# A change to a kernel

A Trainium2 kernel in Tile for eight cores. Each change is traced through the code before it is run; then its result is given, and at the end why.

## The inputs

From the reference program:

~~~python
D_MODEL = 1024
BATCH = 1
SEQ = 256
DEPTH = 2
N_HEADS = 8
HEAD_DIM = D_MODEL // N_HEADS
ROT_DIM = HEAD_DIM // 4
ROPE_THETA = 500000.0
D_FF = ((8 * D_MODEL // 3 + 255) // 256) * 256
MOBA_BLOCK = 256
MOBA_TOPK = 3
MOBA_Q_CHUNK = 64
SB_Q_BLOCK = 128
N_A_LAYERS = DEPTH // 2
N_B_LAYERS = DEPTH - N_A_LAYERS
DEEPNORM_ALPHA = (2.0 * DEPTH) ** 0.25
DEEPNORM_BETA = (8.0 * DEPTH) ** -0.25
LN_EPS = 1e-5
N_SUB = 3
NEG_INF = -1e30
kernel_name = 'yoco_moba_stickbreak_macaron_deepnorm_adaln'
_drawn_inputs = setup_float32
def setup_float32(seed: int = 0) -> dict:
    key = jax.random.key(0)
    ks = jax.random.split(key, 14)
    d, f = D_MODEL, D_FF
    nrm = jax.random.normal
    return {
        'x': nrm(ks[0], (BATCH, SEQ, d), jnp.float32),
        'c': nrm(ks[1], (BATCH, d), jnp.float32),
        'w_ada': nrm(ks[2], (DEPTH, d, 3 * N_SUB * d), jnp.float32) * (0.1 * d ** -0.5),
        'b_ada': nrm(ks[3], (DEPTH, 3 * N_SUB * d), jnp.float32) * 0.01,
        'ln_g': 1.0 + 0.02 * nrm(ks[4], (DEPTH, N_SUB, d), jnp.float32),
        'ln_b': 0.02 * nrm(ks[5], (DEPTH, N_SUB, d), jnp.float32),
        'w_ffn_in': nrm(ks[6], (DEPTH, 2, d, 2 * f), jnp.float32) * d ** -0.5,
        'w_ffn_out': nrm(ks[7], (DEPTH, 2, f, d), jnp.float32) * (f ** -0.5 * DEEPNORM_BETA),
        'w_qkv_a': nrm(ks[8], (N_A_LAYERS, d, 3 * d), jnp.float32) * d ** -0.5,
        'w_q_b': nrm(ks[9], (N_B_LAYERS, d, d), jnp.float32) * d ** -0.5,
        'w_kv_ada': nrm(ks[10], (d, 2 * d), jnp.float32) * (0.1 * d ** -0.5),
        'b_kv_ada': nrm(ks[11], (2 * d,), jnp.float32) * 0.01,
        'w_kv_b': nrm(ks[12], (d, 2 * d), jnp.float32) * d ** -0.5,
        'w_o': nrm(ks[13], (DEPTH, d, d), jnp.float32) * (d ** -0.5 * DEEPNORM_BETA),
    }
def setup_float32(seed=0):
    import zlib
    import numpy as np
    out = dict(_drawn_inputs(seed))
    spreads = {}
    factors = {'b_ada': 8.0, 'b_kv_ada': 8.0}
    for name, (base, spread) in spreads.items():
        noise = np.random.default_rng([zlib.crc32(name.encode()), seed]).standard_normal(out[name].shape)
        drawn = base * np.exp(spread * noise) if base else spread * noise
        out[name] = __import__('jax').numpy.asarray(drawn.astype(out[name].dtype))
    for name, factor in factors.items():
        out[name] = (out[name] * factor).astype(out[name].dtype)
    return out
def setup_inputs():
    return {k: jnp.asarray(v).astype(jnp.bfloat16) for k, v in setup_float32(0).items()}
~~~

## The kernel

This version passes the check below. Parts that the changes do not touch are left out, as marked.

~~~python
import numpy as np
import ml_dtypes
import concourse.bass as bass
import concourse.tile as tile
from concourse import mybir
BF = mybir.dt.bfloat16
F32 = mybir.dt.float32
I32 = mybir.dt.int32
ACT = mybir.ActivationFunctionType
ALU = mybir.AluOpType
AX = mybir.AxisListType
D = 1024
FF = 2816
FS = FF // 8
# ... lines 15 to 19 left out
def input_shard_spec():
    return {
        "c": (None, C8),
        "w_ada": (None, C8, None),
        "w_ffn_out": (None, None, C8, None),
        "w_q_b": (None, None, C8),
        "w_kv_ada": (C8, None),
        "w_o": (None, C8, None),
    }
def _tables():
    half = 16
    inv = np.power(500000.0, -np.arange(half, dtype=np.float64) * 2.0 / 32)
    ang = (np.arange(256, dtype=np.float32)[:, None] * inv.astype(np.float32)[None, :]).astype(np.float64)
    cos, sin = np.cos(ang), np.sin(ang)
    f = np.zeros((128, 384), np.float32)
    f[:, 0:128] = np.eye(128)
# ... lines 36 to 43 left out
    q = np.arange(128)[:, None]
    k = np.arange(128)[None, :]
    b = np.zeros((128, 384), np.float32)
    b[:, 0:128] = np.eye(128)
    b[:, 128:256] = np.where(k <= q, 0.0, -1e30)
    b[:, 256:384] = np.where(k < q, 0.0, -1e30)
    oh = np.zeros((8, 128, 8), np.float32)
# ... lines 51 to 53 left out
class Plan:
    def __init__(self):
# ... lines 56 to 58 left out
        self.cur = None
        self.gap = 0.0
    def add(self, gen, at=None, prio=0.0):
        st = [gen, self.cur[1] if at is None and self.cur else (at or 0.0), None, prio]
        st[2] = next(gen, None)
        if st[2] is not None:
            self.streams.append(st)
    def mark(self, name):
        self.marks[name] = self.cur[1]
    def run(self):
        while self.streams:
            best = None
            for st in self.streams:
                req = st[2]
                while isinstance(req, str) and req in self.marks:
                    st[1] = max(st[1], self.marks[req])
                    self.cur = st
                    req = st[2] = next(st[0], None)
                if req is None or isinstance(req, str):
                    continue
                start = max(st[1], self.free.get(req[0], 0.0))
                key = start + st[3]
                if best is None or key < best[0]:
                    best = (key, start, st)
            self.streams = [st for st in self.streams if st[2] is not None]
            if best is None:
                assert not self.streams, "streams wait for marks that are never set"
                return
            _, start, st = best
            eng, dur, lat = st[2]
            self.gap = start - self.free.get(eng, 0.0)
# ... lines 90 to 92 left out
    def emit(self, st, start):
        self.cur = st
        st[2] = next(st[0], None)
def kernel(tc, ins, outs):
    nc = tc.nc
    G8 = [list(range(8))]
# ... lines 99 to 102 left out
    pid = nc.sync.partition_id()
    x, out = ins["x"], outs[0]
    with (
        tc.sbuf_pool(name="const", bufs=1) as cp,
        tc.sbuf_pool(name="recv", bufs=1) as rp,
# ... lines 108 to 113 left out
    ):
# ... lines 115 to 118 left out
        ada0 = cp.tile([128, 11264], BF, name="ada0", tag="ada")
        adaA = ada0[:, 0:2048]
        xin = cp.tile([128, 2, 1024], BF, name="xin")
# ... lines 122 to 124 left out
        vec2 = cp.tile([96, 128], BF, name="vec2")
        win = [cp.tile([128, 8, 2, FS], BF, name=f"win{i}", tag=f"win{i}") for i in range(3)]
        wout = [cp.tile([128, 3, 1024], BF, name=f"wout{i}", tag=f"wout{i}") for i in range(3)]
        wqkv = cp.tile([128, 8, 3, 128], BF, name="wqkv")
# ... lines 129 to 187 stand in the diff
        nc.vector.memset(onesf[:], 1.0)
        cols = cp.tile([128, 2], BF, name="cols")
        nc.vector.memset(cols[:, 0:1], 1.0)
        nc.vector.memset(cols[:, 1:2], 1024.0)
        steps = cp.tile([128, 2], F32, name="steps")
        nc.vector.memset(steps[:, 0:1], 0.0)
        nc.vector.memset(steps[:, 1:2], D * D * EPS / 8)
        yrecv = [[rp.tile([128, 8, 128], BF, name=f"yr{n}_{h}") for h in range(2)] for n in range(2)] * 3
# ... lines 196 to 204 stand in the diff
                cc.remote_dma_broadcast_einops(dst[:], src, remote_sem=s, repeat="R p f -> S p R f")
                cc.wait_inc(s, 16, acquire=[dst[:]])
            def a2a(dst, src):
                s = next(sems)
                cc.remote_dma_broadcast_einops(dst[:], src, remote_sem=s, rearrange="R p S f -> S p R f")
                cc.wait_inc(s, 16, acquire=[dst[:]])
            plan = Plan()
            PE, VE, SE, PL = "pe", "ve", "se", "pl"
            L = 0.15
            junk_mm = cp.tile([128, 512], BF, name="junk_mm")
            nc.gpsimd.memset(junk_mm[:], 0.0)
            def fill(dst, n):
# ... lines 217 to 223 stand in the diff
            cond = cp.tile([128, 1], BF, name="cond")
            mod0 = cp.tile([128, 72], F32, name="mod0")
            mod1 = cp.tile([128, 88], F32, name="mod1")
            vT = [cp.tile([128, n], F32, name=f"vT{i}") for i, n in enumerate((72, 88, 96))]
            lng, lnb = vT[2][:, 0:48], vT[2][:, 48:96]
            vT1x = cp.tile([128, 88], F32, name="vT1x")
# ... lines 230 to 232 left out
            def ada_mm(pieces, i):
                nb = sum(n for _, n in pieces)
                pa = pbg.tile([128, nb], F32, name="pa", tag="bg")
                o = 0
                for t, n in pieces:
                    for b in range(n):
                        nc.tensor.matmul(pa[:, o : o + 1], t[:, b * 128 : (b + 1) * 128], cond[:], start=True, stop=True)
                        o += 1
                return pa, nb
            def ada_send(pa, nb, i):
                sa = cp.tile([128, nb], F32, name=f"sa{i}")
                nc.vector.tensor_copy(sa[:], pa[:])
                gather(mrecv[i], sa[:])
            def ada_sum(dst, i):
                nc.vector.tensor_reduce(dst, mrecv[i][:].rearrange("p r b -> p b r"), axis=AX.X, op=ALU.add)
            def vec_T(i, t, n):
                pt = pbg.tile([128, n], BF, name="pvt", tag="bg")
                nc.tensor.transpose(pt[:], t[:], ctab[0:n, 0:n])
                return pt
            nc.scalar.activation(ct[:], cvec[:], ACT.Tanh, scale=0.5)
            nc.vector.tensor_scalar(ct[:], ct[:], 1.0, 0.5, op0=ALU.add, op1=ALU.mult)
            nc.vector.tensor_tensor(cond[:], ct[:], cvec[:], op=ALU.mult)
            pw = pmm.tile([128, 512], F32, name="pw", tag="mm")
            fill(pw[:], 4)
            pa, nb = ada_mm([(adaA, 16)], 0)
            ada_send(pa, nb, 0)
            pt = vec_T(0, vec0, 72)
            nc.vector.tensor_copy(vT[0][:], pt[:])
            xT = [cp.tile([128, 8, 128], BF, name=f"xT{h}") for h in range(2)]
            for h in range(2):
                pt = pmm.tile([128, 8, 128], BF, name="pxt", tag="mm")
# ... lines 264 to 270 stand in the diff
            for h in range(2):
                for k in range(8):
                    if k % 2 == 0:
                        nc.vector.tensor_scalar(
                            h0[h][:, k, :], xT[h][:, k, :], mod0[:, 8 + k : 9 + k], mod0[:, k : k + 1], op0=ALU.mult, op1=ALU.add
                        )
                    elif k in (1, 5, 7):
                        nc.scalar.activation(
                            h0[h][:, k, :], xT[h][:, k, :], ACT.Identity, bias=mod0[:, k : k + 1], scale=mod0[:, 8 + k : 9 + k]
                        )
                    else:
                        nc.gpsimd.tensor_scalar(
                            h0[h][:, k, :], xT[h][:, k, :], mod0[:, 8 + k : 9 + k], mod0[:, k : k + 1], op0=ALU.mult, op1=ALU.add
                        )
            plan.free = {PE: 9.5, VE: 10.5, SE: 10.5, PL: 5.0}
            def pick(src, r):
                junk = wp.tile([128, 8], F32, name="junk")
                nc.vector.scalar_tensor_tensor(junk[:], src, 1.0, oh[:], op0=ALU.mult, op1=ALU.mult, accum_out=r)
# ... lines 289 to 294 stand in the diff
            def vec(name):
                return cp.tile([128, 1], F32, name=name)
            def norm_mod(tag, ln, shift, scale):
                g = cp.tile([128, 8], F32, name=f"G{tag}")
                bb = cp.tile([128, 8], F32, name=f"B{tag}")
                gb = cp.tile([128, 8, 2], BF, name=f"GB{tag}")
                nc.vector.scalar_tensor_tensor(g[:], scale, 1.0, lng[:, ln * 8 : ln * 8 + 8], op0=ALU.add, op1=ALU.mult)
                nc.vector.scalar_tensor_tensor(bb[:], scale, 1.0, lnb[:, ln * 8 : ln * 8 + 8], op0=ALU.add, op1=ALU.mult)
                Go[tag] = vec(f"Go{tag}")
                GB[tag] = gb
                yield VE, 0.2, L
                pick(g[:], Go[tag][:])
                nc.vector.tensor_add(bb[:], bb[:], shift)
                nc.vector.tensor_scalar_mul(gb[:, :, 0], g[:], -1.0 / D)
                nc.vector.tensor_scalar_mul(gb[:, :, 1], bb[:], 1.0 / (16 * D))
            def prep(n):
# ... lines 311 to 315 left out
                nc.vector.tensor_scalar(gt[:], modv(gl, gj), 1.0, w, op0=ALU.add, op1=ALU.mult)
                if n < 6:
                    l, j = (0, 3 * n) if n < 3 else (1, 3 * (n - 3))
                    yield from norm_mod(n, m, modv(l, j), modv(l, j + 1))
                gate[m] = vec(f"gate{m}")
                pick(gt[:], gate[m][:])
                if n < 6:
# ... lines 323 to 326 left out
                    yield VE, 0.3, L
                    nc.vector.tensor_mul(gG[m][:], gate[m][:], Go[n][:])
                    nc.vector.tensor_scalar_mul(ga[:], ga[:], ALPHA)
                    nc.vector.tensor_scalar_mul(ba[:], ba[:], ALPHA)
# ... lines 331 to 336 stand in the diff
                for p in pieces:
                    n = p[0].shape[-1]
                    yield PE, 8 * n / 2400 + 0.03, L
                    pc = pbg.tile([2, n], F32, name="pc", tag="bg")
                    for k in range(8):
                        nc.tensor.matmul(pc[:], GB[tag][:, k, :], p[k], start=k == 0, stop=k == 7)
                    yield SE, 0.4, L
                    nc.scalar.copy(r[:, o : o + n], pc[:])
                    o += n
                fix[tag] = r
                plan.mark(f"fix{tag}")
            def rsqrt(v):
                y = wp.tile([128, 1], I32, name="rq_y", bufs=4)
                yield VE, 0.07, L
                nc.vector.tensor_scalar(y[:], v[:].bitcast(I32), -0.5, MAGIC, op0=ALU.mult, op1=ALU.add)
# ... lines 352 to 354 left out
                nc.vector.scalar_tensor_tensor(a[:], y0, y0, v[:], op0=ALU.mult, op1=ALU.mult)
                b = wp.tile([128, 1], F32, name="rq_b", bufs=4)
                yield VE, 0.07, L
                nc.vector.scalar_tensor_tensor(b[:], a[:], 10 / 3, a[:], op0=ALU.subtract, op1=ALU.mult)
                r = wp.tile([128, 1], F32, name="rq_r", bufs=4)
                yield VE, 0.07, L
                nc.vector.scalar_tensor_tensor(r[:], b[:], 5.0, y0, op0=ALU.add, op1=ALU.mult)
                return r[:]
            def stats(n, h):
                s = wp.tile([128, 2], F32, name="st_s", bufs=3)
                yield VE, 0.25, L
                nc.vector.tensor_reduce(s[:], srecv[n - 1][h][:].rearrange("p r f -> p f r"), axis=AX.X, op=ALU.add)
                v = wp.tile([128, 1], F32, name="st_v", bufs=3)
                ms = wp.tile([128, 2], BF, name="st_ms", bufs=3)
                nc.vector.scalar_tensor_tensor(v[:], s[:, 0:1], s[:, 0:1], s[:, 1:2], op0=ALU.mult, op1=ALU.subtract, reverse1=True)
                nc.vector.tensor_copy(ms[:, 0:1], s[:, 0:1])
                yc = yield from rsqrt(v)
                sc = cp.tile([128, 4], F32, name=f"sc{n}_{h}")
                yield VE, 0.45, L
                nc.vector.scalar_tensor_tensor(ms[:, 1:2], v[:], 6.0, yc, op0=ALU.mult, op1=ALU.mult)
                nc.vector.tensor_scalar_mul(sc[:, 0:1], yc, D * 3 / 16)
                nc.vector.scalar_tensor_tensor(sc[:, 1:2], yc, D * D * 9 / 128, yc, op0=ALU.mult, op1=ALU.mult)
                nc.vector.tensor_scalar_mul(sc[:, 2:3], yc, D * 3 / 8)
                nc.vector.scalar_tensor_tensor(sc[:, 3:4], yc, 3 / 8, s[:, 0:1], op0=ALU.mult, op1=ALU.mult)
                yield PE, 0.06, L
                pm = ptr.tile([2, 128], BF, name="pm", tag="tr")
                nc.tensor.transpose(pm[:], ms[:], ident)
                mr = cp.tile([2, 128], BF, name=f"mr{n}_{h}")
                yield VE, 0.13, L
                nc.vector.tensor_copy(mr[:], pm[:])
                sc_all[n, h], mr_all[n, h] = sc, mr
                plan.mark(f"st{n}_{h}")
            def next_res(n, h):
                sc = sc_all[n, h]
                dg = wp.tile([128, 2, 128], F32, name="dg")
                yield SE, 0.6, L
                nc.scalar.activation(dg[:, 0, :], identf, ACT.Copy, scale=sc[:, 2:3])
                nc.scalar.activation(dg[:, 1, :], identf, ACT.Copy, scale=sc[:, 3:4])
                yield PE, 0.45, L
# ... lines 394 to 401 left out
                yield SE, 0.3, L
                nc.scalar.activation(t[:], a[:], ACT.Identity, scale=lnab[n][0][:], bias=lnab[n][1][:])
                t_all[n, h] = t
                if n < 5:
                    yield f"prep{n + 1}"
                    yield SE, 0.3, L
                    tg = wp.tile([128, 128], F32, name="tg", bufs=3)
                    nc.scalar.activation(tg[:], t[:], ACT.Copy, scale=Go[n + 1][:])
                    tg_all[n, h] = tg
                plan.mark(f"t{n}_{h}")
            def evac(n, h, po, scale):
                ys = wp.tile([128, 8, 128], BF, name="ysend", bufs=3)
# ... lines 414 to 430 stand in the diff
                yield VE, 0.26, L
                nc.vector.scalar_tensor_tensor(z[:], pz[:, 0:128], gate[n][:], t_all[n, h][:], op0=ALU.mult, op1=ALU.add)
                zz = wp.tile([128, 2, 128], BF, name="zz")
                yield SE, 0.4, L
                nc.scalar.copy(zz[:, 0, :], z[:])
                nc.scalar.activation(zz[:, 1, :], z[:], ACT.Square)
                yield PE, 0.06, L
                for j in range(2):
# ... lines 439 to 447 stand in the diff
                yield from next_res(n + 1, h)
            def send_k(h, z):
                zk = wp.tile([128, 128], BF, name="zk")
                yield SE, 0.3, L
                nc.scalar.activation(zk[:], z[:], ACT.Copy, scale=Go["k"][:])
                yield PL, 0.05, 2.2
                gather(krecv[h], zk[:])
                plan.mark(f"zk{h}")
            def finish(n, h):
                yield f"t{n}_{h}"
                yield f"prep{n + 1}"
                yield PE, 0.45, L
                pz = psm.tile([128, 130], F32, name="pz", tag="sm")
                fill_gap(pz[:, 0:128], 0.06)
                for r in range(8):
                    nc.tensor.matmul(pz[:, 0:128], yrecv[n][h][:, r, :], ident, start=r == 0, stop=r == 7)
                zg = wp.tile([128, 128], BF, name="zg")
# ... lines 465 to 471 stand in the diff
                pg = pmm.tile([128, FS], F32, name="pg", tag="mm")
                pu = pmm.tile([128, FS], F32, name="pu", tag="mm")
                fill_gap(pg[:], 0.2)
                for k in range(4):
                    nc.tensor.matmul(pg[:], src[:, k, :], wi[:, k, 0, :], start=k == 0, stop=False)
                    nc.tensor.matmul(pu[:], src[:, k, :], wi[:, k, 1, :], start=k == 0, stop=False)
                yield PE, 1.18, 0.0
                for k in range(4, 8):
                    nc.tensor.matmul(pg[:], src[:, k, :], wi[:, k, 0, :], start=False, stop=n == 0 and k == 7)
                    nc.tensor.matmul(pu[:], src[:, k, :], wi[:, k, 1, :], start=False, stop=n == 0 and k == 7)
                hr = r2 = 0.5
                if n > 0:
                    yield f"fix{n}"
                    yield f"st{n}_{h}"
                    hr, r2 = sc_all[n, h][:, 0:1], sc_all[n, h][:, 1:2]
                    yield PE, 0.3, L
                    nc.tensor.matmul(pg[:], mr_all[n, h][:], fix[n][:, 0:FS], start=False, stop=True)
                    nc.tensor.matmul(pu[:], mr_all[n, h][:], fix[n][:, FS : 2 * FS], start=False, stop=True)
                th = wp.tile([128, FS], F32, name="th")
                yield SE, 0.35, L
                nc.scalar.activation(th[:], pg[:], ACT.Tanh, scale=hr)
                q1 = wp.tile([128, FS], F32, name="q1")
                yield VE, 0.44, L
                nc.vector.scalar_tensor_tensor(q1[:], th[:], 1.0, pg[:], op0=ALU.add, op1=ALU.mult)
                act = wp.tile([128, FS], BF, name="act")
                yield VE, 0.44, L
                nc.vector.scalar_tensor_tensor(act[:], pu[:], r2, q1[:], op0=ALU.mult, op1=ALU.mult)
                yield PE, 0.16, L
                pt = ptr.tile([128, 3, 128], BF, name="pat", tag="tr")
                for j in range(3):
                    m = min(128, FS - j * 128)
                    nc.tensor.transpose(pt[0:m, j, :], act[:, j * 128 : j * 128 + m], ident)
                aT = wp.tile([128, 3, 128], BF, name="aT")
                yield VE, 0.2, L
                nc.vector.tensor_copy(aT[:, 0:2, :], pt[:, 0:2, :])
                nc.scalar.copy(aT[0:96, 2, :], pt[0:96, 2, :])
                yield PE, 1.28, L
                po = [pmm.tile([128, 512], F32, name=f"po{i}", tag="mm") for i in range(2)]
                fill_gap(po[0][:], 0.22)
                for i in range(2):
                    for j in range(3):
                        m = min(128, FS - j * 128)
                        nc.tensor.matmul(
                            po[i][:], aT[0:m, j, :], wo_[0:m, j, i * 512 : (i + 1) * 512], start=j == 0, stop=j == 2
                        )
                plan.mark(f"out{n}_{h}")
                yield from send_y(n, h, po, None)
            kT = {}
# ... lines 520 to 525 stand in the diff
                    nc.tensor.matmul(p[:], src[:, k, :], w(k), start=k == 0, stop=False)
                yield f"fix{tag}"
                yield f"st{n}_{h}"
                yield PE, cnt / 2400, L
                nc.tensor.matmul(p[:], mr_all[n, h][:], fix[tag][:], start=False, stop=True)
                return p
            def scores(qT, l, h, mask):
                s = pmm.tile([128, 256], F32, name="psc", tag="mm")
                for j in range(h + 1):
                    o = s[:, j * 128 : (j + 1) * 128]
                    nc.tensor.matmul(o, qT, kT[l, j], start=True, stop=j != h)
                    if j == h:
                        nc.tensor.matmul(o, ident, mask, start=False, stop=True)
# ... lines 539 to 544 stand in the diff
                PT = wp.tile([128, 2, 128], BF, name="PT")
                yield VE, 0.2, L
                nc.vector.tensor_copy(PT[:, 0 : h + 1, :], pt[:])
                yield PE, 0.06 * (h + 1), L
                pot = psm.tile([128, 128], F32, name="pot", tag="sm")
# ... lines 550 to 554 left out
                yield PE, 0.43, L
                po = [pmm.tile([128, 512], F32, name=f"po{i}", tag="mm") for i in range(2)]
                for i in range(2):
                    nc.tensor.matmul(po[i][:], ot[:], wo[l][:, i * 512 : (i + 1) * 512], start=True, stop=True)
                yield from send_y(n, h, po, scale)
            def attn_a(n, h, src):
                p = yield from proj(n, h, src, lambda k: wqkv[:, k, :, :], 384, 1)
# ... lines 562 to 570 left out
                plan.free[SE] = max(plan.free[SE], plan.cur[1]) + 0.55
                yield VE, 0.5, L
                nc.scalar.activation(qk[:, :, 32:128], pv[:, :, 32:128], ACT.Copy, scale=rs)
                nc.scalar.activation(v[:], p[:, 256:384], ACT.Copy, scale=rs)
                nc.vector.scalar_tensor_tensor(ra[:], pv[:, :, 0:32], rs, tc_, op0=ALU.mult, op1=ALU.mult)
                nc.vector.scalar_tensor_tensor(rb[:, :, 0:16], pv[:, :, 16:32], rs, ts0, op0=ALU.mult, op1=ALU.mult)
                nc.vector.scalar_tensor_tensor(rb[:, :, 16:32], pv[:, :, 0:16], rs, ts1, op0=ALU.mult, op1=ALU.mult)
                yield VE, 0.15, L
                nc.vector.tensor_add(qk[:, :, 0:32], ra[:], rb[:])
                yield PE, 0.11, L
                pt = ptr.tile([128, 2, 128], BF, name="pqk", tag="tr")
                for j in range(2):
                    nc.tensor.transpose(pt[:, j, :], qk[:, j, :], ident)
                qkT = cp.tile([128, 2, 128], BF, name=f"qkT{h}")
                yield VE, 0.2, L
                nc.vector.tensor_copy(qkT[:], pt[:])
                kT[0, h] = qkT[:, 1, :]
                plan.mark(f"ka{h}")
                if h:
                    yield "ka0"
                yield PE, 0.06 * (h + 2), L
# ... lines 592 to 599 left out
                yield SE, 0.3 + 0.1 * h, L
                nc.scalar.activation(P[:, 0 : (h + 1) * 128], s, ACT.Exp, bias=mx[:], scale=SCALE, accum_out=sm[:])
                ri = wp.tile([128, 1], F32, name="ri")
                nc.vector.reciprocal(ri[:], sm[:])
                yield from att_out(n, 0, h, P, ri[:])
            def kv_b(h):
                yield f"zk{h}"
                p = yield from proj(3, h, krecv[h], lambda k: wkv[:, k, :, :], 256, "k")
                kb = wp.tile([128, 128], BF, name="kb")
                v = cp.tile([128, 128], BF, name=f"vb{h}")
                vv[1, h] = v
                yield SE, 0.5, L
                nc.scalar.activation(kb[:], p[:, 0:128], ACT.Copy, scale=sc_all[3, h][:, 2:3])
                nc.scalar.activation(v[:], p[:, 128:256], ACT.Copy, scale=sc_all[3, h][:, 2:3])
                yield PE, 0.06, L
                pt = ptr.tile([128, 128], BF, name="pkt", tag="tr")
                nc.tensor.transpose(pt[:], kb[:], ident)
                k = cp.tile([128, 128], BF, name=f"kbT{h}")
                yield SE, 0.2, L
                nc.scalar.copy(k[:], pt[:])
                kT[1, h] = k[:]
                plan.mark(f"kb{h}")
            def attn_b(n, h, src):
                p = yield from proj(n, h, src, lambda k: wq[:, k, :], 128, 4)
                qb = wp.tile([128, 128], BF, name="qb")
                yield SE, 0.25, L
                nc.scalar.activation(qb[:], p[:], ACT.Copy, scale=sc_all[n, h][:, 2:3])
                yield PE, 0.06, L
                pt = ptr.tile([128, 128], BF, name="pqt", tag="tr")
                nc.tensor.transpose(pt[:], qb[:], ident)
                qT = wp.tile([128, 128], BF, name="qbT")
                yield VE, 0.15, L
                nc.vector.tensor_copy(qT[:], pt[:])
                for j in range(h + 1):
                    yield f"kb{j}"
                yield PE, 0.06 * (h + 2), L
# ... lines 636 to 638 left out
                yield SE, 0.25 + 0.1 * h, L
                nc.scalar.activation(keep[:, 0:K], s, ACT.Tanh, scale=SCALE / 2)
                yield VE, 0.15 + 0.1 * h, L
                nc.vector.tensor_scalar(keep[:, 0:K], keep[:, 0:K], -0.5, 0.5, op0=ALU.mult, op1=ALU.add)
# ... lines 643 to 645 left out
                nc.vector.tensor_tensor_scan(
                    pr[:, 0:K][:, ::-1], keep[:, 0:K][:, ::-1], keep[:, 0:K][:, ::-1], 1.0, op0=ALU.mult, op1=ALU.bypass
# ... lines 648 to 651 left out
                yield from att_out(n, 1, h, P, None)
            def half_stream(h):
                for n in range(6):
                    src = h0[h] if n == 0 else zrecv[n - 1][h]
# ... lines 656 to 661 stand in the diff
                    else:
                        yield from attn_b(n, h, src)
                    if n < 5:
                        yield from finish(n, h)
# ... lines 666 to 676 stand in the diff
                nc.vector.tensor_add(dst, dst, bias)
            def win_pieces(w):
                return [[w[:, k, g, :] for k in range(8)] for g in range(2)]
            def flat(w):
                return [[w[:, k].rearrange("p a b -> p (a b)") for k in range(8)]]
# ... lines 682 to 742 stand in the diff
                nc.scalar.activation(dgg[:], identf, ACT.Copy, scale=gate[5][:])
                yield PE, 0.25, L
                pgb = pbg.tile([128, 128], F32, name="pgb", tag="bg")
                nc.tensor.matmul(pgb[:], onesf[:], dgg[:], start=True, stop=True)
                yield SE, 0.3, L
                nc.scalar.copy(gbc[:], pgb[:])
                plan.mark("gbc")
            gbc = cp.tile([128, 128], F32, name="gbc")
            srck = ins["w_kv_b"].rearrange("(k p) f -> p k f", p=128)
            def at(t):
                plan.cur[1] = max(plan.cur[1], t)
            def last(h):
                yield f"t5_{h}"
                yield "gbc"
                yield PE, 0.2, L
# ... lines 758 to 760 left out
                yield SE, 0.3, L
                nc.scalar.copy(tT[:], ptt[:])
                yield PE, 0.45, L
                pz = psm.tile([128, 128], F32, name="pz5", tag="sm")
                for r in range(8):
                    nc.tensor.matmul(pz[:], ident, yrecv[5][h][:, r, :], start=r == 0, stop=r == 7)
                zl = wp.tile([128, 128], F32, name="zl")
                yield VE, 0.26, L
                nc.vector.tensor_mul(zl[:], pz[:], gbc[:])
# ... lines 770 to 772 left out
                yield PL, 0.05, 2.2
# ... lines 774 to 784 left out
                nc.vector.tensor_scalar_add(v[:], mv[:, 1:2], EPS)
                yc = yield from rsqrt(v)
                rs = wp.tile([128, 1], F32, name="frs")
                nb = wp.tile([128, 1], F32, name="fnb")
# ... lines 789 to 794 stand in the diff
                    yield SE, 0.5, L
                    nc.scalar.activation(o[:, sl], zr[:, sl], ACT.Identity, bias=nb[:], scale=rs[:])
                    yield VE, 0.6, L
                    nc.vector.tensor_mul(o[:, sl], o[:, sl], gfin[:, sl])
                    nc.vector.tensor_add(o[:, sl], o[:, sl], bfin[:, sl])
                    nc.sync.dma_start(out=out[0, h * 128 : (h + 1) * 128, sl], in_=o[:, sl])
            for i in range(3):
# ... lines 802 to 806 stand in the diff
~~~

## The check

Each version is built for the chip and then run in the instruction-level simulator with its race detector on. The run must end, and the outputs must be finite and agree with the reference within bounds. A version can fail by a data race, a semaphore race, a deadlock, NaN or inf, wrong values, a read of memory that it has not written, or a refusal by the build. The simulator fills memory that was never written with NaN and refuses most reads of bytes that still belong to an earlier tile. Tile gives a tile its slot at its first write; tiles of one tag take their slots in the order in which the code first writes them, while other ready work may be reordered; a deadlock over slots is found when the kernel is built.

## Change 1, to the kernel above

~~~diff
--- before.py
+++ after.py
@@ -129,59 +129,69 @@
         wkv = cp.tile([128, 8, 2, 128], BF, name="wkv")
         wq = cp.tile([128, 8, 128], BF, name="wq")
         wo = [cp.tile([128, 1024], BF, name=f"wo{i}") for i in range(2)]
-        window = []
-        def dma(out, in_, w=3):
-            d = nc.sync.dma_start(out=out, in_=in_)
-            if len(window) >= w:
-                tc.add_manual_dep(
-                    d.ins, window[-w].ins.name,
-                    mybir.DependencyInfo(mybir.DependencyClass.Sync, mybir.DependencyReason.DATA), reason="pace loads",
-                )
-            window.append(d)
-        def load_win(i):
+        queue = []
+        def dma(out, in_, key=None):
+            queue.append((int(np.prod(out.shape)) * 2, lambda: nc.sync.dma_start(out=out, in_=in_), key))
+        def need(key):
+            while any(q[2] == key for q in queue):
+                queue.pop(0)[1]()
+        def pump(size, after=None):
+            while queue and size > 0:
+                n, go, _ = queue.pop(0)
+                d = go()
+                size -= n
+                if after is not None:
+                    tc.add_manual_dep(
+                        d.ins, after.ins.name,
+                        mybir.DependencyInfo(mybir.DependencyClass.Sync, mybir.DependencyReason.DATA), reason="pace loads",
+                    )
+                    after = None
+        def load_win(i, step=2):
             src = ins["w_ffn_in"][i // 2, i % 2].rearrange("(k p) f -> p k f", p=128)
-            for k0 in range(0, 8, 2):
+            for k0 in range(0, 8, step):
                 for gu in range(2):
-                    dma(out=win[i][:, k0 : k0 + 2, gu, :], in_=src[:, k0 : k0 + 2, bass.ds(pid * FS + gu * FF, FS)])
+                    dma(win[i][:, k0 : k0 + step, gu, :], src[:, k0 : k0 + step, bass.ds(pid * FS + gu * FF, FS)], f"win{i}")
         def load_wout(i):
             src = ins["w_ffn_out"][i // 2, i % 2]
             for j in range(3):
                 m = min(128, FS - j * 128)
-                dma(out=wout[i][0:m, j, :], in_=src[j * 128 : j * 128 + m])
-        def load_ada(dst, src, n):
-            for o in range(0, n, 768):
-                m = min(768, n - o)
-                dma(out=dst[:, o : o + m], in_=src[:, o : o + m])
+                dma(wout[i][0:m, j, :], src[j * 128 : j * 128 + m], f"wout{i}")
+        def load_ada(dst, src, n, key, step=1024):
+            for o in range(0, n, step):
+                m = min(step, n - o)
+                dma(dst[:, o : o + m], src[:, o : o + m], key)
         nc.sync.dma_start(out=cvec[:], in_=ins["c"].rearrange("a p -> p a"))
         nc.sync.dma_start(out=adaA, in_=ins["w_ada"][0, :, 0:2048])
         nc.scalar.dma_start(out=ctab[:], in_=bT[:, :])
-        nc.sync.dma_start(out=xin[:, 0], in_=x[0, 0:128, :])
-        nc.sync.dma_start(out=xin[:, 1], in_=x[0, 128:256, :])
+        nc.scalar.dma_start(out=xin[:], in_=x[0].rearrange("(h p) d -> p h d", p=128))
         nc.scalar.dma_start(out=vec0[:], in_=ins["b_ada"][0].rearrange("(r p) -> r p", p=128))
         load_win(0)
+        pump(1 << 30)
         nc.scalar.dma_start(out=vec2[0:48], in_=ins["ln_g"].rearrange("l j (c p) -> (l j c) p", p=128))
         nc.scalar.dma_start(out=vec2[48:96], in_=ins["ln_b"].rearrange("l j (c p) -> (l j c) p", p=128))
         nc.sync.dma_start(out=xown[:], in_=x[0].rearrange("(h p) d -> p h d", p=128)[:, :, bass.ds(pid * 128, 128)])
         nc.sync.dma_start(out=oh[:], in_=oT_[bass.ds(pid, 1)].rearrange("a p c -> p (a c)"))
-        load_ada(ada0[:, 2048:5120], ins["w_ada"][0, :, 2048:5120], 3072)
+        load_ada(ada0[:, 2048:5120], ins["w_ada"][0, :, 2048:5120], 3072, "ada1", 1536)
         load_wout(0)
+        pump(1 << 30)
         nc.sync.dma_start(out=ftile[:], in_=fT[:, :])
         nc.sync.dma_start(out=vec1[0:72], in_=ins["b_ada"][1].rearrange("(r p) -> r p", p=128))
         nc.sync.dma_start(out=vec1[72:88], in_=ins["b_kv_ada"].rearrange("(r p) -> r p", p=128))
         srcq = ins["w_qkv_a"][0].rearrange("(k p) f -> p k f", p=128)
         for j in range(3):
-            dma(out=wqkv[:, :, j, :], in_=srcq[:, :, bass.ds(pid * 128 + j * 1024, 128)])
-        dma(out=wo[0][:], in_=ins["w_o"][0])
-        load_ada(ada0[:, 5120:9216], ins["w_ada"][0, :, 5120:9216], 4096)
+            dma(wqkv[:, :, j, :], srcq[:, :, bass.ds(pid * 128 + j * 1024, 128)], 1)
+        load_ada(ada0[:, 5120:9216], ins["w_ada"][0, :, 5120:9216], 4096, "ada2")
+        dma(wo[0][:], ins["w_o"][0], "wo0")
         load_win(1)
         load_wout(1)
         gfin = cp.tile([128, 1024], BF, name="gfin")
         bfin = cp.tile([128, 1024], BF, name="bfin")
         def late_loads():
-            dma(out=wq[:], in_=ins["w_q_b"][0].rearrange("(k p) f -> p k f", p=128))
-            dma(out=wo[1][:], in_=ins["w_o"][1])
-            dma(out=gfin[:], in_=ins["ln_g"][1, 2:3, :].to_broadcast([128, 1024]))
-            dma(out=bfin[:], in_=ins["ln_b"][1, 2:3, :].to_broadcast([128, 1024]))
+            dma(wq[:], ins["w_q_b"][0].rearrange("(k p) f -> p k f", p=128), 4)
+            dma(wo[1][:], ins["w_o"][1], "wo1")
+        def last_loads():
+            dma(gfin[:], ins["ln_g"][1, 2:3, :].to_broadcast([128, 1024]), "fin")
+            dma(bfin[:], ins["ln_b"][1, 2:3, :].to_broadcast([128, 1024]), "fin")
         ident = ctab[:, 0:128]
         identf = ftile[:, 0:128]
         onesf = cp.tile([128, 128], F32, name="onesf")
@@ -196,9 +206,9 @@
         zrecv = [[rp.tile([128, 8, 128], BF, name=f"zr{n}_{h}") for h in range(2)] for n in range(2)] * 3
         srecv = [[rp.tile([128, 8, 2], F32, name=f"sr{n}_{h}") for h in range(2)] for n in range(5)]
         krecv = [rp.tile([128, 8, 128], BF, name=f"kr_{h}") for h in range(2)]
-        mrecv = [rp.tile([128, 8, nb], F32, name=f"mr{i}") for i, nb in enumerate((16, 24, 32, 88))]
+        mrecv = [rp.tile([128, 8, nb], F32, name=f"mr{i}") for i, nb in enumerate((16, 24, 32, 40, 48))]
         shared = [t[:] for g in (*yrecv[:2], *zrecv[:2], *srecv) for t in g] + [t[:] for t in (*krecv, *mrecv)]
-        with tc.collective(replica_groups=G8, shared_outs=shared, sems=40) as cc:
+        with tc.collective(replica_groups=G8, shared_outs=shared, sems=41) as cc:
             sems = iter(cc.sems)
             def gather(dst, src):
                 s = next(sems)
@@ -217,7 +227,7 @@
                 for _ in range(n):
                     nc.tensor.matmul(dst, junk_mm[:, 0:128], junk_mm[:, 0 : dst.shape[-1]], start=True, stop=True)
             def fill_gap(dst, per):
-                n = int((plan.gap - 0.15) / per)
+                n = int((plan.gap * 0.7 - 0.15) / per)
                 if n > 0:
                     fill(dst, min(n, 48))
             ct = cp.tile([128, 1], F32, name="ct")
@@ -264,7 +274,7 @@
                 for k in range(8):
                     nc.tensor.transpose(pt[:, k, :], xin[:, h, k * 128 : (k + 1) * 128], ident)
                 nc.scalar.copy(xT[h][:], pt[:])
-            fill(pw[:], 6)
+            fill(pw[:], 2)
             ada_sum(mod0[:, 0:16], 0)
             nc.vector.tensor_add(mod0[:, 0:16], mod0[:, 0:16], vT[0][:, 0:16])
             nc.vector.tensor_scalar_add(mod0[:, 8:16], mod0[:, 8:16], 1.0)
@@ -289,6 +299,7 @@
             def modv(l, j):
                 if l == 0:
                     return mod0[:, j * 8 : (j + 1) * 8]
+                j = j if j < 3 else j + 2
                 return mod1[:, j * 8 : (j + 1) * 8]
             Go, GB, gate, gG, lnab, fix = {}, {}, {}, {}, {}, {}
             weights = {}
@@ -331,6 +342,7 @@
                     lnab[n] = (ga, ba)
                 plan.mark(f"prep{n}")
             def col_fix(tag, pieces):
+                need(f"win{ {0: 0, 2: 1, 3: 2, 5: 3}[tag]}" if tag in (0, 2, 3, 5) else tag)
                 tot = sum(p[0].shape[-1] for p in pieces)
                 r = cp.tile([2, tot], BF, name=f"cf{tag}")
                 o = 0
@@ -414,17 +426,18 @@
                 lo, hi = (ys[:, o : o + 4, :].rearrange("p a b -> p (a b)") for o in (0, 4))
                 if scale is None:
                     nc.scalar.copy(lo, po[0][:])
-                    nc.vector.tensor_copy(hi, po[1][:])
+                    d = nc.vector.tensor_copy(hi, po[1][:])
                 else:
                     nc.scalar.activation(lo, po[0][:], ACT.Copy, scale=scale)
-                    nc.vector.tensor_scalar(hi, po[1][:], scale, None, op0=ALU.mult)
-                return ys
+                    d = nc.vector.tensor_scalar(hi, po[1][:], scale, None, op0=ALU.mult)
+                return ys, d
             def send_y(n, h, po, scale):
                 plan.free[SE] = max(plan.free[SE], plan.cur[1]) + 0.5
                 yield VE, 0.6, L
-                ys = evac(n, h, po, scale)
-                yield PL, 0.05, 2.4
+                ys, d = evac(n, h, po, scale)
+                yield PL, 0.05, 2.0
                 a2a(yrecv[n][h], ys[:])
+                pump(300_000, d)
             def side(n, h, pz):
                 z = cp.tile([128, 128], F32, name=f"z{n}_{h}")
                 z_all[n, h] = z
@@ -439,9 +452,10 @@
                     nc.tensor.matmul(pz[:, 128 + j : 129 + j], zz[:, j, :], cols[:, j : j + 1], start=True, stop=True)
                 ss = wp.tile([128, 2], F32, name="ss")
                 yield VE, 0.07, L
-                nc.vector.tensor_add(ss[:], pz[:, 128:130], steps[:])
-                yield PL, 0.05, 1.6
+                d = nc.vector.tensor_add(ss[:], pz[:, 128:130], steps[:])
+                yield PL, 0.05, 1.3
                 gather(srecv[n][h], ss[:])
+                pump((500_000, 1_300_000)[h], d)
                 if n == 2:
                     plan.add(send_k(h, z))
                 yield from stats(n + 1, h)
@@ -465,7 +479,7 @@
                 yield VE, 0.26, L
                 nc.vector.scalar_tensor_tensor(zg[:], pz[:, 0:128], gG[n][:], tg_all[n, h][:], op0=ALU.mult, op1=ALU.add)
                 plan.add(side(n, h, pz))
-                yield PL, 0.05, 2.2
+                yield PL, 0.05, 1.9
                 gather(zrecv[n][h], zg[:])
             def ffn(n, h, src, wi, wo_):
                 yield PE, 1.18, 0.0
@@ -520,6 +534,7 @@
             vv = {}
             def proj(n, h, src, w, cnt, tag):
                 yield PE, 8 * cnt / 2400 + 0.05, 0.0
+                need(tag)
                 p = pmm.tile([128, cnt], F32, name="pproj", tag="mm")
                 fill_gap(p[:], max(cnt, 64) / 2400)
                 for k in range(8):
@@ -539,6 +554,7 @@
                 return s[:, 0 : (h + 1) * 128]
             def att_out(n, l, h, P, scale):
                 yield PE, 0.06 * (h + 1), L
+                need(f"wo{l}")
                 pt = ptr.tile([128, h + 1, 128], BF, name="ptt", tag="tr")
                 for j in range(h + 1):
                     nc.tensor.transpose(pt[:, j, :], P[:, j * 128 : (j + 1) * 128], ident)
@@ -656,6 +672,8 @@
                     if n in (0, 2, 3, 5):
                         i = {0: 0, 2: 1, 3: 2, 5: 3}[n]
                         yield f"win{i}"
+                        need(f"win{i}")
+                        need(f"wout{i}")
                         yield from ffn(n, h, src, win[i], wout[i])
                     elif n == 1:
                         yield from attn_a(n, h, src)
@@ -666,11 +684,12 @@
                 yield from last(h)
             def ada_stream(i, pieces, dst, bias):
                 yield PE, 0.027 * sum(n for _, n in pieces), L
+                need(f"ada{i}")
                 pa, nb = ada_mm(pieces, i)
                 plan.mark(f"ada{i}")
                 yield VE, 0.1, L
                 ada_send(pa, nb, i)
-                yield PL, 0.05, 2.6
+                yield PL, 0.05, 2.2
                 yield VE, 0.3, L
                 ada_sum(dst, i)
                 yield VE, 0.1, L
@@ -682,61 +701,78 @@
             def until(t):
                 yield "nop", 0.0, 0.0
             def prep_stream():
-                yield VE, 0.2, L
+                yield PE, 0.65, L
+                pa, nb = ada_mm([(ada0[:, 2048:5120], 24)], 1)
+                yield VE, 0.1, L
+                ada_send(pa, nb, 1)
+                plan.cur[1] += 0.3
+                yield PE, 0.3, L
                 pt = vec_T(2, vec2, 96)
+                yield VE, 0.2, L
                 nc.vector.tensor_copy(vT[2][:], pt[:])
+                yield PE, 0.15, L
                 pt = pbg.tile([128, 2, 128], BF, name="pxo", tag="bg")
                 for h in range(2):
                     nc.tensor.transpose(pt[:, h, :], xown[:, h, :], ident)
+                yield SE, 0.4, L
                 for h in range(2):
                     t_all[0, h] = cp.tile([128, 128], F32, name=f"t0_{h}")
                     nc.scalar.activation(t_all[0, h][:], pt[:, h, :], ACT.Copy, scale=ALPHA)
-                at(13.5)
-                yield from ada_stream(1, [(ada0[:, 2048:5120], 24)], mod0[:, 16:40], vT[0][:, 16:40])
+                plan.cur[1] += 1.0
+                yield VE, 0.3, L
+                ada_sum(mod0[:, 16:40], 1)
+                yield VE, 0.1, L
+                nc.vector.tensor_add(mod0[:, 16:40], mod0[:, 16:40], vT[0][:, 16:40])
                 yield from prep(1)
                 for h in range(2):
                     yield SE, 0.3, L
                     tg_all[0, h] = cp.tile([128, 128], F32, name=f"tg0_{h}")
                     nc.scalar.activation(tg_all[0, h][:], t_all[0, h][:], ACT.Copy, scale=Go[1][:])
                     plan.mark(f"t0_{h}")
-                at(19.0)
+                at(21.0)
                 yield from col_fix(1, flat(wqkv))
-                at(23.0)
+                at(24.0)
                 yield from ada_stream(2, [(ada0[:, 5120:9216], 32)], mod0[:, 40:72], vT[0][:, 40:72])
                 ada1 = cp.tile([128, 11264], BF, name="ada1", tag="ada")
-                load_ada(ada1[:, 0:9216], ins["w_ada"][1, :, :], 9216)
-                load_ada(ada1[:, 9216:11264], ins["w_kv_ada"][:, :], 2048)
+                load_ada(ada1[:, 0:3072], ins["w_ada"][1, :, 0:3072], 3072, "ada3", 1536)
+                load_ada(ada1[:, 9216:11264], ins["w_kv_ada"][:, :], 2048, "ada3")
                 load_win(2)
                 for j in range(2):
-                    dma(out=wkv[:, :, j, :], in_=srck[:, :, bass.ds(pid * 128 + j * 1024, 128)])
+                    dma(wkv[:, :, j, :], srck[:, :, bass.ds(pid * 128 + j * 1024, 128)], "k")
                 load_wout(2)
+                load_ada(ada1[:, 3072:9216], ins["w_ada"][1, :, 3072:9216], 6144, "ada4")
                 late_loads()
                 yield VE, 0.3, L
                 pt = vec_T(1, vec1, 88)
-                nc.vector.tensor_copy(vT1x[:], pt[:])
+                nc.vector.tensor_copy(vT1x[:, 0:24], pt[:, 0:24])
+                nc.vector.tensor_copy(vT1x[:, 24:40], pt[:, 72:88])
+                nc.vector.tensor_copy(vT1x[:, 40:88], pt[:, 24:72])
                 yield from prep(2)
-                at(29.0)
+                at(32.0)
                 yield from col_fix(2, win_pieces(win[1]))
                 yield "out0_1"
                 win.append(cp.tile([128, 8, 2, FS], BF, name="win3", tag="win0"))
                 wout.append(cp.tile([128, 3, 1024], BF, name="wout3", tag="wout0"))
                 load_win(3)
                 load_wout(3)
+                last_loads()
                 plan.mark("win3")
-                at(40.0)
-                yield from ada_stream(3, [(ada1, 88)], mod1[:], vT1x[:])
+                at(41.0)
+                yield from ada_stream(3, [(ada1[:, 0:3072], 24), (ada1[:, 9216:11264], 16)], mod1[:, 0:40], vT1x[:, 0:40])
                 yield from prep(3)
-                yield from norm_mod("k", 2, mod1[:, 72:80], mod1[:, 80:88])
+                yield from norm_mod("k", 2, mod1[:, 24:32], mod1[:, 32:40])
+                at(47.0)
+                yield from col_fix(3, win_pieces(win[2]))
+                yield from col_fix("k", flat(wkv))
+                at(56.0)
+                yield from ada_stream(4, [(ada1[:, 3072:9216], 48)], mod1[:, 40:88], vT1x[:, 40:88])
+                for h in range(2):
+                    plan.add(kv_b(h), prio=0.3)
                 yield from prep(4)
                 yield from prep(5)
                 yield from prep(6)
-                at(47.0)
-                yield from col_fix(3, win_pieces(win[2]))
-                yield from col_fix("k", flat(wkv))
-                for h in range(2):
-                    plan.add(kv_b(h), prio=0.3)
                 yield from col_fix(4, [[wq[:, k, :] for k in range(8)]])
-                at(60.0)
+                at(68.0)
                 yield from col_fix(5, win_pieces(win[3]))
                 yield SE, 0.3, L
                 dgg = cp.tile([128, 128], F32, name="dgg")
@@ -789,6 +825,7 @@
                 yield VE, 0.2, L
                 nc.vector.tensor_scalar_mul(rs[:], yc, 3 / 8)
                 nc.vector.scalar_tensor_tensor(nb[:], yc, -3 / 8, mv[:, 0:1], op0=ALU.mult, op1=ALU.mult)
+                need("fin")
                 o = wp.tile([128, 1024], BF, name="o")
                 for i in range(2):
                     sl = slice(i * 512, (i + 1) * 512)
@@ -802,5 +839,6 @@
                 plan.marks[f"win{i}"] = 0.0
             plan.add(half_stream(0), at=10.2, prio=0.0)
             plan.add(half_stream(1), at=11.2, prio=0.05)
-            plan.add(prep_stream(), at=11.0, prio=0.4)
+            plan.add(prep_stream(), at=14.0, prio=0.4)
             plan.run()
+            assert not queue
~~~

### Trace

1. Hunks in order.
 - Loads: windowed `dma` becomes `queue`, `need`, `pump`; weight loads carry keys; `xin` becomes one scalar-queue DMA; `gfin`/`bfin` move to `last_loads`.
 - `mrecv` goes from (16,24,32,88) to (16,24,32,40,48); `sems` 40 to 41.
 - `fill_gap` is scaled by 0.7; `fill(pw[:], 6)` becomes 2.
 - `modv` adds 2 to `j` from 3 up in layer 1.
 - `need(...)` enters `col_fix`, `proj`, `att_out`, `half_stream`, `ada_stream`, `last`.
 - `evac` also returns its vector instruction; `send_y` and `side` call `pump(..., d)`.
 - `prep_stream` is rebuilt: ada group 1 first, ada 3 split into 3 and 4, `vT1x` permuted, `kv_b` later, tags "bg" and "ada" used.
 - Stream start is 14.0; `assert not queue` is added.

2. Does a deferred lambda capture the wrong slices? `dma(out, in_, key)` binds its own locals per call, so `go()` in `pump` uses the right pair even after `o`, `k0` or `j` moved on. `int(np.prod(out.shape)) * 2` for one `wqkv` piece is 128·8·128·2 = 262144. `pump` reuses the name `n` only locally.

3. Is each weight issued before its first reader in program order?
 - win0, ada1 (cols 2048:5120) and wout0 are flushed by the two `pump(1 << 30)` calls, before any plan step.
 - wqkv has key 1. `proj(..., 1)` runs `need(tag)` before its matmuls, and `col_fix(1)` runs it on entry.
 - wo0: `att_out` calls `need("wo0")`.
 - ada2: `need(f"ada{i}")` stands before `ada_mm`.
 - win1/wout1: `half_stream` at n=2 and `col_fix(2)`. The f-string dictionary gives "win1" for tag 2, "win2" for 3, "win3" for 5; tags 1, 4 and "k" pass unchanged and match their keys.

4. `need` does nothing when the key is not yet queued. Could a reader run before the enqueue?
 - win2 is queued after ada group 2. The n=3 FFN follows `finish(2, h)`, which yields "prep3", set later in the same `prep_stream`. Closed.
 - "k": `kv_b` is added only after `col_fix("k")`.
 - 4 and "wo1" are queued by `late_loads()` before prep2; n=4 waits for prep4.
 - win3: `yield f"win{i}"` for i=3 waits for the mark set after `load_win(3)`, `load_wout(3)` and `last_loads()`. The "fin" key is therefore queued too before `last`, which follows n=5.
 - `late_loads` precedes these in FIFO order, and `need` pops everything in front of the key, so order never skips.

5. Does the queue end empty? The last entries are "fin", and `need("fin")` in `last` pops all before them. Nothing is enqueued after. The assertion holds.

6. Slot reuse by deferred writes. `ada1` shares tag "ada" with `ada0`. Its first DMA is queued after `ada_stream(2)` emitted every `ada0` read, and the read of 2048:5120 is earlier still. `win3` takes win0's slot: the "out0_1" mark comes after h=1's n=0 matmuls, but are h=0's emitted as well? h=0 starts at 10.2 with prio 0.0 against 11.2 and 0.05 and runs the same steps; `prep_stream` also passes `prep(2)` and at(32.0) first. The reads stand in front under the printed numbers, as they did under the old wait on the same mark. For wout0, the mark is set after the `po` matmuls. Old-tile reads are ordered by Tile through the release.

7. Manual dependence: could `d` waiting on `after` make a cycle? In `send_y`, `d` comes from `evac`, emitted earlier; in `side` it is the `tensor_add` just above. The DMA stands later than `after` in the program, and the vector instruction needs only loads already issued. A win3 DMA waiting for win0's PE readers also looks backwards. Every edge runs from later to earlier, and the in-order sync queue adds only edges of that kind. No cycle.

8. Removing the window lets more DMAs fly at once. The Trainium skill orders a dependent reader by the completion semaphore only; Tile emits those waits for tracked tile accesses, and the destinations here are disjoint slices. Pacing was not what ordered them.

9. Modulation layout. Group 3 is 24 + 16 = 40 blocks into `mod1[:, 0:40]`: layer-1 j=0..2, then the kv pair at 24:32 and 32:40, which `norm_mod("k", ...)` reads. Group 4 is 48 blocks into 40:88. `modv(1,3)` gives column 40, `modv(1,8)` gives 80:88. `vT1x` takes pt 0:24, 72:88, 24:72 into 0:24, 24:40, 40:88; rows 72:88 of `vec1` are `b_kv_ada`. All 88 columns are written and match. Source columns 3072:9216 are 6144 = 48·128.

10. Readers before group 4: `prep(3)` with n=3 reads layer-1 j=0 and 1, and its gate is layer 0's third. `prep(4)` reads j=2 and 3,4, after `ada_stream(4)`. `prep(5)` and `prep(6)` follow. No early read of columns 40:88.

11. Semaphores: y exchanges 12, z 10, s 10, k 2, ada now 5 makes 39. The final exchange in `last` lies in left-out lines; two there give 41, and the old count with 4 ada gathers gives 40 by the same sum. The raised constant agrees, one semaphore per transfer.

12. Receive-buffer reuse: `yrecv[n+2]` is sent only after `zrecv[n+1]` arrived from every core, which each sends after its `yrecv` sums. `krecv` and `mrecv` are never reused, so the later `kv_b` exposes nothing.

13. PSUM "bg": pa is copied before `vec_T(2)` writes, pt is copied before `pxo`, `pxo` is evacuated before the next. Among printed lines only `prep_stream` and its callees write that tag, in sequence, so even one buffer suffices. In "mm", `kv_b` holds `pproj` while waiting for `st3_h`; that stats path uses "tr" and vector tiles, so its release needs no new "mm" slot. `attn_b` has copied `p` to `qb` before waiting for `kb{j}`. Pool sizes and the line allocating next_res's `a` are left out.

14. `prep_stream` order: `lng`/`lnb` come from `vT[2]`, copied before `prep(1)`. `t_all[0, h]` is written before `tg_all[0, h]` and the `t0_h` mark. `ada_sum` for group 1 follows its gather, whose `wait_inc` acquires `mrecv[1]`. `plan.cur` is set once the generator is past its first yield.

15. `xin[:]` as [128,2,1024] from "(h p) d -> p h d" puts row h·128+p at [p,h], which the transposes expect. Space: sa and mrecv totals are 40+48 = 88, unchanged. The shortened fills only write scratch values that `start=True` later overwrites.

16. Weighing: no fault was found. The riskiest new access is the FFN n=5 read of `win[3]`, whose load now sits in a Python queue; `need(f"win{i}")` after the win3 mark closes it. What remains is slot order under the shifted plan times. The forecast is a pass.

Verdict before the run: it passes the check (chance of passing: 84 in 100).

### Result

The version passed the check.

## Why change 1 passed

A near version read memory that it had not written, or went out of bounds:

~~~text
concourse.bass_interp.WorkerFailure: Worker process crashed during simulation: 1 (exit code 1), 2 (exit code 1), 3 (exit code 1), 4 (exit code 1), 5 (exit code 1), 7 (exit code 1)
Worker 1 raised RuntimeError: Attempt to read data for sbuf tensor win2_131 (id: 18) accessed memory that's uninitialized
(The other workers' errors are in this exception's `raised`, and on stderr.)
~~~

From that version to this one (the hunks that bear on the fault; 7 others are left out):

~~~diff
--- before.py
+++ after.py
@@ -131,9 +131,12 @@
         wo = [cp.tile([128, 1024], BF, name=f"wo{i}") for i in range(2)]
         queue = []
-        def dma(out, in_, size=None):
-            queue.append((size or int(np.prod(out.shape)) * 2, lambda: nc.sync.dma_start(out=out, in_=in_)))
+        def dma(out, in_, key=None):
+            queue.append((int(np.prod(out.shape)) * 2, lambda: nc.sync.dma_start(out=out, in_=in_), key))
+        def need(key):
+            while any(q[2] == key for q in queue):
+                queue.pop(0)[1]()
         def pump(size, after=None):
             while queue and size > 0:
-                n, go = queue.pop(0)
+                n, go, _ = queue.pop(0)
                 d = go()
                 size -= n
@@ -148,14 +151,14 @@
             for k0 in range(0, 8, step):
                 for gu in range(2):
-                    dma(win[i][:, k0 : k0 + step, gu, :], src[:, k0 : k0 + step, bass.ds(pid * FS + gu * FF, FS)])
+                    dma(win[i][:, k0 : k0 + step, gu, :], src[:, k0 : k0 + step, bass.ds(pid * FS + gu * FF, FS)], f"win{i}")
         def load_wout(i):
             src = ins["w_ffn_out"][i // 2, i % 2]
             for j in range(3):
                 m = min(128, FS - j * 128)
-                dma(wout[i][0:m, j, :], src[j * 128 : j * 128 + m])
-        def load_ada(dst, src, n, step=1024):
+                dma(wout[i][0:m, j, :], src[j * 128 : j * 128 + m], f"wout{i}")
+        def load_ada(dst, src, n, key, step=1024):
             for o in range(0, n, step):
                 m = min(step, n - o)
-                dma(dst[:, o : o + m], src[:, o : o + m])
+                dma(dst[:, o : o + m], src[:, o : o + m], key)
         nc.sync.dma_start(out=cvec[:], in_=ins["c"].rearrange("a p -> p a"))
         nc.sync.dma_start(out=adaA, in_=ins["w_ada"][0, :, 0:2048])
@@ -340,4 +343,5 @@
                 plan.mark(f"prep{n}")
             def col_fix(tag, pieces):
+                need(f"win{ {0: 0, 2: 1, 3: 2, 5: 3}[tag]}" if tag in (0, 2, 3, 5) else tag)
                 tot = sum(p[0].shape[-1] for p in pieces)
                 r = cp.tile([2, tot], BF, name=f"cf{tag}")
@@ -667,4 +673,6 @@
                         i = {0: 0, 2: 1, 3: 2, 5: 3}[n]
                         yield f"win{i}"
+                        need(f"win{i}")
+                        need(f"wout{i}")
                         yield from ffn(n, h, src, win[i], wout[i])
                     elif n == 1:
@@ -726,11 +735,11 @@
                 yield from ada_stream(2, [(ada0[:, 5120:9216], 32)], mod0[:, 40:72], vT[0][:, 40:72])
                 ada1 = cp.tile([128, 11264], BF, name="ada1", tag="ada")
-                load_ada(ada1[:, 0:3072], ins["w_ada"][1, :, 0:3072], 3072, 1536)
-                load_ada(ada1[:, 9216:11264], ins["w_kv_ada"][:, :], 2048)
+                load_ada(ada1[:, 0:3072], ins["w_ada"][1, :, 0:3072], 3072, "ada3", 1536)
+                load_ada(ada1[:, 9216:11264], ins["w_kv_ada"][:, :], 2048, "ada3")
                 load_win(2)
                 for j in range(2):
-                    dma(wkv[:, :, j, :], srck[:, :, bass.ds(pid * 128 + j * 1024, 128)])
+                    dma(wkv[:, :, j, :], srck[:, :, bass.ds(pid * 128 + j * 1024, 128)], "k")
                 load_wout(2)
-                load_ada(ada1[:, 3072:9216], ins["w_ada"][1, :, 3072:9216], 6144)
+                load_ada(ada1[:, 3072:9216], ins["w_ada"][1, :, 3072:9216], 6144, "ada4")
                 late_loads()
                 yield VE, 0.3, L
~~~

Weight loads now sit in a Python list, and `pump` issues them by byte budget after sends (`pump(300_000, d)`, `pump((500_000, 1_300_000)[h], d)`). Nothing in that budget knows which tile the next matmul reads. The mark for win2 is set to 0.0 from the start, so `yield f"win{i}"` does not wait for its load.

What keeps it right is `need(f"win{i}")` and `need(f"wout{i}")` before `ffn`, and the `need(...)` at the head of `col_fix`. `need` pops the queue in order until no entry has that key, so the `dma_start` stands in the program before the first read and Tile can order the read behind it. A load still in the list is no instruction, so there is nothing to wait for.

The near version had such a list and drained it with `pump` by byte count, without keys or `need`; its pump budgets are not printed. Its message, "sbuf tensor win2_131 ... uninitialized", names the tile filled by `load_win(2)`: 8 pieces of 128·2·352·2 = 180,224 bytes, 1,441,792 in all, queued behind `ada1` pieces. The reader is likely `col_fix(3, ...)` or the n = 3 `ffn`; the message names neither. The rule, from the code and the message: a load must be issued in program order before its reader. `need` works only if the key is already queued. For win2 that holds, since `load_win(2)` precedes `prep3`, for which `finish(2, h)` waits.

The trace in hindsight. The forecast was right. Steps 3 and 4 decided it: they put a full flush or a `need` before the weight readers they check, and each enqueue before its `need`. Step 16 singled out win3, while the near run broke on win2, whose mark never waits; the closing line is the same.

Step 13 is false in "only `prep_stream` and its callees write that tag": the setup code also calls `ada_mm([(adaA, 16)], 0)` and `vec_T(0, vec0, 72)`, both on "bg". Each is copied out before the next, so nothing follows from it. Step 15 is false for one of its shortened fills: no printed line overwrites `pw` after `fill(pw[:], 2)`. That fill is harmless because no printed line reads `pw`; only the `fill_gap` targets are overwritten by a later `start=True` matmul.

Step 6 guessed that h = 0's win0 reads are emitted before "out0_1", and steps 11 and 13 rested on left-out lines (the final exchange, the pool sizes). The pass settles those doubts for this build in the simulator; the chip was not run.

To carry over. When loads move into a deferred queue drained by byte count, check for every reader that something forces its own load out of the queue first, and that the load was enqueued before that forcing call.
